# A change to a kernel

A Trainium2 kernel in Tile. Each change is traced through the code before it is run; then its result is given, and at the end why.

## The inputs

From the reference program:

~~~python
D_MODEL = 1024
BATCH = 1
SEQ = 1024
DEPTH = 2
CTX_LEN = 256
GRID_W = 64
D_MIX = D_MODEL
D_SSD = D_MIX // 2
SSD_HEAD_DIM = 64
SSD_HEADS = D_SSD // SSD_HEAD_DIM
SSD_GROUPS = 2
SSD_HPG = SSD_HEADS // SSD_GROUPS
SSD_STATE = 128
SSD_CONV = 3
SSD_CHUNK = 128
D_S5 = D_MIX - D_SSD
S5_CH = 16
S5_GROUPS = D_S5 // S5_CH
S5_STATE = 64
FFN_CONV = 3
D_FF = 2816
XBC_DIM = D_SSD + 2 * SSD_GROUPS * SSD_STATE
D_PROJ = D_SSD + XBC_DIM + 2 * SSD_HEADS + D_S5
NORM_EPS = 1e-6
kernel_name = 'hybrid_bidir_ssd_s5_flow_block'
~~~

The reference program's inputs, by name, type and shape:

~~~text
x: float32 [1, 1024, 1024]
c: float32 [1, 1024]
ctx: float32 [1, 256, 1024]
c_ctx: float32 [1024]
w_ada: float32 [2, 1024, 6144]
b_ada: float32 [2, 6144]
g_pre_mix: float32 [2, 1024]
g_post_mix: float32 [2, 1024]
g_pre_ffn: float32 [2, 1024]
g_post_ffn: float32 [2, 1024]
w_in: float32 [2, 1024, 2064]
ssd_conv_w: float32 [2, 3, 1024]
ssd_conv_b: float32 [2, 1024]
ssd_dt_bias: float32 [2, 2, 8]
ssd_a_log: float32 [2, 2, 8]
ssd_d: float32 [2, 8]
ssd_norm_g: float32 [2, 512]
s5_a_re: float32 [2, 2, 32, 64]
s5_a_im: float32 [2, 2, 32, 64]
s5_log_dt: float32 [2, 2, 32]
s5_b_re: float32 [2, 32, 64, 16]
s5_b_im: float32 [2, 32, 64, 16]
s5_c_re: float32 [2, 32, 16, 64]
s5_c_im: float32 [2, 32, 16, 64]
s5_d: float32 [2, 512]
s5_glu_w: float32 [2, 512, 512]
s5_glu_b: float32 [2, 512]
w_out: float32 [2, 1024, 1024]
ffn_w_up: float32 [2, 1024, 5632]
ffn_conv_w: float32 [2, 3, 5632]
ffn_conv_b: float32 [2, 5632]
ffn_w_down: float32 [2, 2816, 1024]
~~~

## The kernel

This version passes the check below. Parts that the changes do not touch are left out, as marked.

~~~python
import math
from contextlib import ExitStack
import concourse.bass as bass
import concourse.tile as tile
from concourse import mybir
from concourse._compat import with_exitstack
F32 = mybir.dt.float32
F32R = mybir.dt.float32r
I32 = mybir.dt.int32
AF = mybir.ActivationFunctionType
OP = mybir.AluOpType
AX = mybir.AxisListType
P = 128
# ... lines 14 to 16 left out
CTX = 256
TOK = SEQ + CTX
DEPTH = 2
NCH = TOK // P
NG = 32
GP = 16
NS = 64
CH = 16
T8 = 8
GAP = 2
CA = TOK // 8 + GAP
EPS = 1e-6
MAGIC = 12582912.0
HB = 640
# ... lines 31 to 33 left out
def dap(t, offset, dims):
    return bass.AP(tensor=t.tensor, offset=t.offset + offset, ap=[list(d) for d in dims])
class Queue:
    def __init__(self, kern, eng):
        self.kern, self.eng, self.last = kern, eng, None
# ... lines 39 to 47 left out
class Kern:
    def __init__(self, ctx, tc, I, out):
        self.ctx, self.tc, self.nc, self.I, self.out = ctx, tc, tc.nc, I, out
        self.dff = I["ffn_w_down"].shape[1]
        self.pe, self.sp = Queue(self, tc.nc.tensor), Queue(self, tc.nc.sync)
        self.bg, self.fg, self.late, self.flags, self.fgn, self.ytb = [], [], [], set(), 1, 2
    def pools(self):
# ... lines 55 to 62 left out
        self.dram = ctx.enter_context(tc.tile_pool(name="dram", bufs=1, space=bass.MemoryType.DRAM))
    def pool(self, name, bufs=1, **kw):
        return self.tc.tile_pool(name=name, bufs=bufs, reuse_waits="tile", **kw)
    def tick(self, n=1):
        for _ in range(n):
            late, self.late = self.late, []
            for k, f in late:
                if k:
                    self.late.append((k - 1, f))
                else:
                    f()
            for _ in range(self.fgn):
                while self.fg and next(self.fg[0], StopIteration) is StopIteration:
                    self.fg.pop(0)
            while self.bg:
                it = self.bg.pop(0)
                if next(it, StopIteration) is not StopIteration:
                    self.bg.append(it)
                    break
    def defer(self, k, f):
        self.late.append((k, f))
    def flush(self):
        while self.late:
            k, f = self.late.pop(0)
            f()
    def order(self, later, first):
        self.tc.add_manual_dep(later.ins, first.ins.name,
                               mybir.DependencyInfo(mybir.DependencyClass.NoSync, mybir.DependencyReason.DATA),
                               reason="order of a queue")
    def flag(self, name, it):
        self.flags.add(name)
        def run():
            yield from it
            self.flags.discard(name)
        return run()
    def psum(self, name="ps"):
        return self.pss.tile([P, 512], F32, name=name, tag="ps")
    def consts(self):
# ... lines 101 to 112 left out
        self.eye16 = c.tile([P, CH], F32, name="eye16")
        nc.vector.tensor_reduce(self.eye16, self.ident.rearrange("p (b c) -> p c b", c=CH), axis=AX.X, op=OP.add)
        self.sel = c.tile([P, 32], F32, name="sel")
        nc.vector.tensor_reduce(self.sel, self.ident.rearrange("p (j r) -> p r j", r=32),
                                axis=AX.X, op=OP.add)
    def vexp(self, out, x, shape, pool=None):
        nc, v = self.nc, self.nc.vector
        pool = pool or self.tiny
        mk = lambda n, dt=F32: pool.tile(list(shape), dt, name=n)
# ... lines 122 to 140 left out
    def sincos(self, s, c, x, shape):
        nc, v = self.nc, self.nc.vector
        mk = lambda n: self.tiny.tile(list(shape), F32, name=n)
# ... lines 144 to 153 left out
        for cc in (c2, c3, rest):
            v.scalar_tensor_tensor(r, k, -cc, r, op0=OP.mult, op1=OP.add)
# ... lines 156 to 184 left out
    def s5_tables(self, l, pool, pa):
        nc, I = self.nc, self.I
# ... lines 187 to 189 left out
        cN = pool.tile([P, 2, GP, CH], F32, name="cN")
        bb = pool.tile([P, 2, 2, GP, CH], F32, name="bb")
        dcol = pool.tile([P, 4], F32, name="dcol")
        if True:
            if True:
                rows = pa.tile([32, 4, P], F32, name="rows", tag="big", bufs=2)
                self.sp.dma_start(rows[:, 0], dap(I["s5_a_re"], l * 2 * NG * NS, [[P, 32], [1, P]]))
                self.sp.dma_start(rows[:, 1], dap(I["s5_a_im"], l * 2 * NG * NS, [[P, 32], [1, P]]))
                ldt = pa.tile([32, 2], F32, name="ldt")
                self.sp.dma_start(ldt, dap(I["s5_log_dt"], l * 2 * NG, [[2, 32], [1, 2]]))
                crow = pa.tile([P, 2, 4, NS], F32, name="crow", tag="big", bufs=2)
                for j, nm in enumerate(("s5_c_re", "s5_c_im")):
                    self.sp.dma_start(crow[:, j], dap(I[nm], l * NG * CH * NS, [[NS, P], [P * NS, 4], [1, NS]]))
                drow = pa.tile([4, P], F32, name="drow")
                self.sp.dma_start(drow, dap(I["s5_d"], l * 512, [[P, 4], [1, P]]))
# ... lines 205 to 207 left out
                for j in range(2):
                    v.tensor_tensor(rows[:, 2 + j].rearrange("p (a n) -> p a n", a=2),
                                    rows[:, j].rearrange("p (a n) -> p a n", a=2),
                                    step.unsqueeze(2).to_broadcast([32, 2, NS]), op=OP.mult)
                yield
                ps = self.psum()
# ... lines 214 to 217 left out
                for j in range(2):
                    ps = self.psum()
                    for b4 in range(4):
                        for h in range(2):
                            self.pe.matmul(ps[h * NS:(h + 1) * NS, b4 * P:(b4 + 1) * P], crow[:, j, b4], self.ident,
                                             start=True, stop=True, tile_position=(0, h * NS))
                    for h in range(2):
                        pp = slice(h * NS, (h + 1) * NS)
                        nc.scalar.copy(cN[pp, j], ps[pp].rearrange("p (g a c) -> p g a c", a=2, c=CH)[:, :, h])
                ps = self.psum()
                self.pe.transpose(ps[:, :4], drow, self.ident[:4, :4])
                v.tensor_copy(dcol, ps[:, :4])
                brow = pa.tile([P, 2, GP, CH], F32, name="brow", tag="big", bufs=2)
                for j, nm in enumerate(("s5_b_re", "s5_b_im")):
                    self.sp.dma_start(brow[:, j], dap(I[nm], l * NG * NS * CH, [[CH, P], [2 * NS * CH, GP], [1, CH]]))
# ... lines 233 to 244 left out
                for a, b0, n in ((1, 1, 1), (2, 1, 2), (4, 1, 4)):
                    o = slice(a + b0, a + b0 + n)
                    bs = slice(b0, b0 + n)
# ... lines 248 to 257 left out
                v.tensor_scalar(nr[:, 3], nl[:, 1], -1.0, None, op0=OP.mult)
                self.cmul(v, fr[:, 0], fr[:, 1], nr[:, 0], pw[:, 1, 1], nl[:, 0], nr[:, 3], t1[:, 0], t2[:, 0])
                v.tensor_tensor(fr, fr, nr[:, 2:3].to_broadcast([P, 2, 32]), op=OP.mult)
                yield
                u1 = pa.tile([P, GP, CH], F32, name="u1")
                u2 = pa.tile([P, GP, CH], F32, name="u2")
                for d in range(2):
                    fb = lambda j: fr[:, j, d * GP:(d + 1) * GP].unsqueeze(2).to_broadcast([P, GP, CH])
                    self.cmul(v, bb[:, 0, d], bb[:, 1, d], fb(0), fb(1), brow[:, 0], brow[:, 1], u1, u2)
                sq = pa.tile([P, 2, 32], F32, name="sq")
                l8 = pw[:, 0, 8], pw[:, 1, 8]
                self.cmul(v, sq[:, 0], sq[:, 1], *l8, *l8, t1[:, 0], t2[:, 0])
                for i, (re, im) in enumerate((l8, (sq[:, 0], sq[:, 1]))):
                    v.tensor_copy(lam[:, i, 0], re)
# ... lines 272 to 278 stand in the diff
        a = par[0][:, j, 0:n, dg:dg + G]
        if rev:
            a = a[:, ::-1]
        return a.rearrange("p k g -> p g k").unsqueeze(3).to_broadcast([P, G, n, CH])
    def s5_tabw(self, l, T, par, pool, engs):
        nc = self.nc
        pw, cN, bb, dcol = par
        G = 2
        def put(w, gs, d):
            ps = self.psum()
            for g in range(G):
                for j in range(2):
                    self.pe.transpose(ps[:, (2 * g + j) * P:(2 * g + j + 1) * P],
                                        w[j][:, g].rearrange("p k c -> p (k c)"), self.ident)
            ws = pool.tile([P, G, 2 * P], F32, name="ws")
            nc.scalar.copy(ws.rearrange("p g n -> p (g n)"), ps)
            self.defer(1, lambda: self.sp.dma_start(T["wt"][:, gs, d].rearrange("p g j n -> p g (j n)"), ws))
        for e in range(GP // G):
            for d in range(2):
                gs = slice(G * e, G * e + G)
                dg = d * GP + G * e
                w = [pool.tile([P, G, 8, CH], F32, name=f"w{j}", bufs=2) for j in range(2)]
                m = [pool.tile([P, G, 8, CH], F32, name=f"m{d}{j}") for j in range(2)]
                bq = lambda j: bb[:, j, d, gs].unsqueeze(2).to_broadcast([P, G, 8, CH])
                self.cmul(engs[d], w[0], w[1], self.s5_powers(par, 0, 8, d == 0, dg, G),
                          self.s5_powers(par, 1, 8, d == 0, dg, G), bq(0), bq(1), m[0], m[1])
                self.defer(0, lambda w=w, gs=gs, d=d: put(w, gs, d))
                yield
# ... lines 307 to 313 stand in the diff
        for bd in bds:
            nc.gpsimd.memset(bd, 0.0)
# ... lines 316 to 325 stand in the diff
                for j in range(2):
                    self.pe.matmul(pk[32 * i:32 * i + 32, :P],
                                     bds[d][:, j, i].rearrange("p a c -> p (a c)"),
                                     cc[j][:, g, k0:k0 + 8].rearrange("p k c -> p (k c)"),
                                     start=j == 0, stop=j == 1, tile_position=(0, 32 * i))
        def fold(pk, kks, q, d):
            pkv = pk[:, :P].rearrange("p (k c) -> p k c", c=CH)
            if d == 0:
                v.tensor_copy(kks[:, 7:15], pkv)
                v.scalar_tensor_tensor(kks[:, 7], self.eye16, dcol[:, q:q + 1], kks[:, 7], op0=OP.mult, op1=OP.add)
            else:
                v.tensor_copy(kks[:, 0:7], pkv[:, 0:7])
                v.tensor_tensor(kks[:, 7], pkv[:, 7], kks[:, 7], op=OP.add)
                self.defer(1, lambda: self.sp.dma_start(dap(kk, q * P * 240, [[240, P], [1, 240]]),
                                                        kks.rearrange("p k c -> p (k c)")))
        for q in range(4):
            kks = pool.tile([P, 15, CH], F32, name="kks")
            for d in range(2):
                eng = engs[d]
                for h in range(2):
                    pp = slice(h * NS, (h + 1) * NS)
                    nc.scalar.copy(bds[d][pp, :, :, h, :], bb[pp, :, d, 4 * q:4 * q + 4])
                pk = self.psum()
                for e in range(2):
                    g0 = 4 * q + G * e
                    gs = slice(g0, g0 + G)
                    dg = d * GP + g0
                    m = [pool.tile([P, G, 9, CH], F32, name=f"m{j}") for j in range(2)]
                    cc = [pool.tile([P, G, 9, CH], F32, name=f"w{j}", bufs=2) for j in range(2)]
                    cq = lambda j: cN[:, j, gs].unsqueeze(2).to_broadcast([P, G, 9, CH])
                    self.cmul(eng, cc[0], cc[1], self.s5_powers(par, 0, 9, d == 1, dg, G),
                              self.s5_powers(par, 1, 9, d == 1, dg, G), cq(0), cq(1), m[0], m[1])
                    eng.tensor_scalar(cc[1], cc[1], -1.0, None, op0=OP.mult)
                    self.defer(0, lambda cc=cc, pk=pk, d=d, g0=g0, e=e: put(cc, pk, d, g0, e))
                    if e == 1:
                        self.defer(0, lambda pk=pk, kks=kks, q=q, d=d: fold(pk, kks, q, d))
                    yield
# ... lines 363 to 369 stand in the diff
        for t in range(T8):
            self.sp.dma_start(U[t * CH:(t + 1) * CH],
                                   dap(ud, (m * P * T8 + t) * CA, [[T8 * CA, CH], [CH * T8 * CA, 8], [1, CA]]))
        self.defer(3, lambda: self.sp.dma_start(ut[:, 8 * m:8 * m + 8], U))
        return U
    def s5_inputs(self, T, m, U, X, pool):
        nc = self.nc
        for g in range(4 * m, 4 * m + 4):
            W = pool.tile([P, 2, 2, P], F32, name="tabW", bufs=2)
            self.sp.dma_start(W, T["wt"][:, g])
            for d in range(2):
                ps = self.psum()
                pv = ps[:, :2 * CA].rearrange("p (j c) -> p j c", j=2)
                for j in range(2):
                    for h in range(2):
                        self.pe.matmul(pv[h * NS:(h + 1) * NS, j], W[:, d, j, h * NS:(h + 1) * NS],
                                         U[:, 2 * (g % 4) + h], start=True, stop=True, tile_position=(0, h * NS))
                nc.scalar.copy(X[:, :, d * GP + g, 1 - d:1 - d + CA], pv)
        for d in range(2):
            self.s5_pairs(T, X, d, m, False)
    def s5_pairs(self, T, X, d, m, post, pool=None):
        v = self.nc.vector
        cs, n = CA + 1, CA // 2
        o = (d * GP + 4 * m) * cs
        a, b = ((0, 1), (2, 1))[d] if post else ((1, 2), (1, 0))[d]
        def col(c, swap=False):
            return bass.AP(tensor=X.tensor, offset=X.offset + o + c + (32 * cs if swap else 0),
                           ap=[list(X.ap[0]), [-32 * cs if swap else 32 * cs, 2], [cs, 4], [2, n]])
        lam = T["lam"][:, 0, :, d * GP + 4 * m:d * GP + 4 * m + 4].unsqueeze(3)
        lm = [lam[:, 0:1].to_broadcast([P, 2, 4, n]), lam[:, 1:3].to_broadcast([P, 2, 4, n])]
        t = pool.tile([P, 2, 4, n], F32, name="sp") if post else \
            self.wp.tile([P, 2, 4, n], F32, name="sp", tag="adaw", bufs=1)
# ... lines 402 to 404 left out
    def s5_scan(self, T, X, pool):
        v = self.nc.vector
        cs = CA + 1
        def col(cf, cb, swap=False):
            return bass.AP(tensor=X.tensor, offset=X.offset + cf + (32 * cs if swap else 0),
                           ap=[list(X.ap[0]), [-32 * cs if swap else 32 * cs, 2], [GP * cs + cb - cf, 2], [cs, GP]])
        lam = T["lam"][:, 1].rearrange("p r (d g) -> p r d g", d=2)
        lm = lam[:, 0:1].to_broadcast([P, 2, 2, GP]), lam[:, 1:3]
        nc_ = CTX // T8
        for s in range(CA // 2 - GAP // 2):
            if s == 0:
                continue
            if s < nc_ // 2:
                cf, cb = 2 * s + 2, nc_ - 2 - 2 * s
            else:
                cf = 2 * s + GAP + 2
                cb = CA - 2 - (2 * s - nc_)
            if s == nc_ // 2:
                v.tensor_copy(X[:, :, 0:GP, nc_ + GAP], X[:, :, 0:GP, nc_])
                v.tensor_copy(X[:, :, GP:, CA], X[:, :, GP:, 0])
            cur = col(cf, cb)
            t1 = pool.tile([P, 2, 2, GP], F32, name="sc1", bufs=2)
            t2 = pool.tile([P, 2, 2, GP], F32, name="sc2", bufs=2)
            v.tensor_tensor(t1, col(cf - 2, cb + 2), lm[0], op=OP.mult)
            v.tensor_tensor(t2, col(cf - 2, cb + 2, True), lm[1], op=OP.mult)
# ... lines 430 to 479 stand in the diff
        v = nc.vector
        pr = self.prs[l] = {}
        rows = par.tile([P, P], F32, name="rows", tag="rows", bufs=1)
        segs = [("b_ada", 48), ("g_pre_mix", 8), ("g_post_mix", 8), ("g_pre_ffn", 8), ("g_post_ffn", 8),
                ("ssd_conv_w", 24), ("ssd_conv_b", 8), ("s5_glu_b", 4), ("ssd_norm_g", 4)]
        r = 0
        off = {}
        for nm, n in segs:
            q.dma_start(rows[r:r + n], dap(I[nm], l * n * P, [[P, n], [1, P]]))
            off[nm] = r
            r += n
        yield
        ps = self.psum()
        self.pe.transpose(ps[:, :r], rows[:r], self.ident[:r, :r])
# ... lines 494 to 499 left out
        for i in range(2):
            fr = par.tile([P, P], F32, name="frows", tag="rows", bufs=1)
            n = 2 * nt
            if i == 0:
                q.dma_start(fr[:n], dap(I["ffn_conv_w"], l * 3 * nt * P, [[P, n], [1, P]]))
            else:
                q.dma_start(fr[:nt], dap(I["ffn_conv_w"], (l * 3 + 2) * nt * P, [[P, nt], [1, P]]))
                q.dma_start(fr[nt:n], dap(I["ffn_conv_b"], l * nt * P, [[P, nt], [1, P]]))
            yield
            ps = self.psum()
# ... lines 510 to 514 left out
        q.dma_start(small[:, 0:16], dap(I["ssd_dt_bias"], l * 16, [[0, P], [1, 16]]))
        q.dma_start(small[:, 16:32], dap(I["ssd_a_log"], l * 16, [[0, P], [1, 16]]))
        for h in range(2):
            q.dma_start(small[h * 64:(h + 1) * 64, 32:36], dap(I["ssd_d"], l * 8 + h, [[0, 64], [2, 4]]))
# ... lines 519 to 525 left out
    def cond(self):
        nc, v = self.nc, self.nc.vector
        rows = self.wp.tile([16, P], F32, name="crows", tag="raw")
        self.sp.dma_start(rows[0:8], dap(self.I["c"], 0, [[P, 8], [1, P]]))
        self.sp.dma_start(rows[8:16], dap(self.I["c_ctx"], 0, [[P, 8], [1, P]]))
        ps = self.psum()
# ... lines 532 to 536 left out
    def ada(self, l, pr, blocks, tags, ahead, gap=0):
# ... lines 538 to 543 left out
        raws, ps = {}, None
        for n in range(len(todo) + ahead):
            if n < len(todo):
# ... lines 547 to 549 left out
                self.sp.dma_start(raws[n], dap(w, (l * D + k2 * 2 * P) * 6 * D + blocks[i] * 512,
                                               [[6 * D, P], [P * 6 * D, 2], [1, 512]]))
            if n >= ahead:
                i, k2 = todo[n - ahead]
                raw = raws.pop(n - ahead)
                if ps is None:
                    ps = self.psum()
                for kk in range(2):
                    k = 2 * k2 + kk
                    j = k % 4
                    self.pe.matmul(ps[32 * j:32 * j + 32], self.cv[:, k, 30 - 2 * i:62 - 2 * i], raw[:, kk],
                                   start=i == 0 and k < 4, stop=i == nb - 1 and k >= 4, tile_position=(0, 32 * j))
            for _ in range(1 + gap):
                yield
        sb = self.wp.tile([P, 512], F32, name="adas", tag="adaw", bufs=1)
        nc.scalar.copy(sb, ps)
        yield
        ps = self.psum()
# ... lines 568 to 570 left out
        c0 = 4 * blocks[0]
        v.tensor_tensor(pr["ada"][:, c0:c0 + 4 * nb].rearrange("p (i j) r -> p i j r", j=4),
                        ps[:, :4 * m].rearrange("p (j i r) -> p i j r", j=4, r=2),
                        pr["b_ada"][:, c0:c0 + 4 * nb].rearrange("p (i j) -> p i j", j=4).unsqueeze(3)
# ... lines 575 to 590 left out
    def split(self, src, nk, n=P, eng=None):
# ... lines 592 to 596 left out
        self.sp.last = nc.sync.dma_start(raw[:, :m].rearrange("p (k n) -> p k n", n=n), src)
        nc.scalar.copy(hi[:, :m], raw[:, :m])
# ... lines 599 to 601 left out
    def mm3(self, ps, w, a, sl, first=True, last=True):
        mm = self.nc.tensor.matmul
        whi, wlo = w
        for k, (ahi, alo) in enumerate(a):
            mm(ps, whi[:, k], ahi[:, sl], start=first and k == 0, stop=False)
            mm(ps, whi[:, k], alo[:, sl], start=False, stop=False)
            i = mm(ps, wlo[:, k], ahi[:, sl], start=False, stop=last and k == len(a) - 1)
        self.pe.last = i
    def unit(self, n, dt=F32, name="un"):
        return self.act.tile([P, UN], dt, name=name, tag="act")[:, :n]
    def stats(self, xs, n, pool, bufs=3):
# ... lines 613 to 622 left out
        ps = self.psum()
# ... lines 624 to 629 left out
        for j0 in range(0, nt, 4):
            m = min(4, nt - j0)
            ps = self.psum()
# ... lines 633 to 635 left out
            nc.scalar.copy(R[:, j0 * P:(j0 + m) * P], ps[:, :m * P])
        return R
    def segs(self, t0, n):
        c = max(0, min(CTX - t0, n))
        return [(slice(a, b), r) for a, b, r in ((0, c, 1), (c, n, 0)) if a < b]
    def prenorm(self, xs, blk, R, A, B, out, pool):
        nc, v = self.nc, self.nc.vector
        t0, n, _ = blk
# ... lines 644 to 650 left out
    def split_act(self, t, n):
        hi, lo = self.unit(n, F32R, "ahi"), self.unit(n, F32R, "alo")
        self.nc.scalar.copy(hi, t)
        self.nc.vector.tensor_tensor(lo, t, hi.bitcast(F32), op=OP.subtract)
        return hi, lo
    def postnorm(self, xs, blk, G, pool, save):
        nc, v = self.nc, self.nc.vector
        t0, n, _ = blk
        R = yield from self.stats(xs, n, pool)
        for k in range(KT):
# ... lines 661 to 663 left out
            for sl, r in self.segs(t0, n):
                v.scalar_tensor_tensor(xs[k][:, sl], xs[k][:, sl], G[:, k, r:r + 1], xk[:, sl], op0=OP.mult, op1=OP.add)
# ... lines 666 to 668 left out
    def load_block(self, blk, pool):
        nc = self.nc
        t0, n, _ = blk
# ... lines 672 to 684 left out
    def save_block(self, xs, blk):
        t0, n, _ = blk
        for k in range(KT):
            self.sp.dma_start(self.xd[:, k, t0:t0 + n], xs[k])
    def store_out(self, xs, blk, pool):
        nc = self.nc
        t0, n, _ = blk
# ... lines 692 to 700 left out
    def win(self, l, c0, n=P):
# ... lines 702 to 711 left out
        for b, (c0, nc_) in enumerate(((0, HB // T8 + GAP), (HB // T8 + GAP, HB // T8))):
# ... lines 713 to 731 left out
        for _, t0, n, ps in self.proj((dhi, dlo), H, parts):
            h = t0 // HB
            nc.scalar.copy(dtT[64 * h:64 * h + 64, t0 - h * HB:t0 - h * HB + n], ps[:64])
    def proj_z(self, l, H, m, w, parts, xbc, pool, tanh=False):
        nc = self.nc
        for _, t0, n, ps in self.proj(w, H, parts):
            zb = pool.tile([P, 384], F32, name="zb", tag="cvt", bufs=2)[:, :n]
            if tanh:
                zt = pool.tile([P, 384], F32, name="zt")[:, :n]
                nc.scalar.activation(zt, ps, AF.Tanh, scale=0.5)
                nc.scalar.activation(zb, ps, AF.Copy, scale=0.5)
                nc.vector.scalar_tensor_tensor(zb, zt, 1.0, zb, op0=OP.add, op1=OP.mult)
            else:
                nc.scalar.activation(zb, ps, AF.Silu)
            self.defer(0, lambda t0=t0, n=n, zb=zb: self.sp.dma_start(xbc[m, :, t0:t0 + n], zb))
            yield
# ... lines 748 to 807 left out
        for c0, m, pv in pvs:
# ... lines 809 to 827 left out
        ps = self.psum()
# ... lines 829 to 834 left out
        ps = self.psum()
# ... lines 836 to 846 left out
        ps = self.psum()
# ... lines 848 to 853 left out
        S.update(te=g(te), etot=g(etot), lcum=g(lcum))
# ... lines 855 to 863 left out
        ps = self.psum()
# ... lines 865 to 868 left out
    def ssd_state(self, cs, S, xbc, dr, pool):
        nc = self.nc
        XB, XT, XE = {}, {}, {}
        hb = None
        for t in range(len(cs) + 3):
            if t < len(cs):
                c = cs[t]
                XB[t] = pool.tile([P, 6, P], F32, name="xb", bufs=2)
                self.sp.dma_start(XB[t], xbc[4:10, :, c * P:(c + 1) * P].rearrange("m p t -> p m t"))
            t -= 1
            if 0 <= t < len(cs):
                c, xb = cs[t], XB.pop(t)
                xt = XT[t] = pool.tile([P, 768], F32, name="xs", bufs=3)
                ps = self.psum()
                for i in range(4):
                    self.pe.transpose(ps[:, i * P:(i + 1) * P], xb[:, i], self.ident)
                nc.scalar.copy(xt[:, :512], ps)
                ps = self.psum()
                for i in range(2):
                    self.pe.transpose(ps[:, i * P:(i + 1) * P], xb[:, 4 + i], self.ident)
                nc.scalar.copy(xt[:, 512:], ps[:, :2 * P])
                if c != 2:
                    XE[t] = self.ssd_xe(xt[:, :512], c, 1, S, pool)
            t -= 1
            if 0 <= t < len(cs):
                c, xt = cs[t], XT.pop(t)
                self.sp.dma_start(dr["xt"][c], xt)
                if c != 2:
                    hb = self.ssd_chain(self.ssd_sum(xt[:, 512:], XE.pop(t)), hb, c, 1, S, pool, "hb")
                    self.defer(1, lambda c=c, hb=hb: self.sp.dma_start(dr["hb"][c], hb))
            yield
# ... lines 900 to 915 left out
    def ssd_loads(self, c, dr, xbc, out, pool):
        nc = self.nc
        C = dict(c=c)
        C["xt"] = pool.tile([P, 768], F32, name="xso", bufs=3)
        self.sp.dma_start(C["xt"], dr["xt"][c])
        if out:
# ... lines 922 to 926 left out
            C["bc"] = pool.tile([P, 4, P], F32, name="bc", bufs=3)
            self.last = self.sp.dma_start(C["bc"], xbc[8:12, :, c * P:(c + 1) * P].rearrange("m p t -> p m t"))
        return C
    def ssd_first(self, C, hf, S, xbc, dr, pool):
# ... lines 931 to 935 left out
        if "R" in C:
            C["xf"] = pool.tile([P, 4, P], F32, name="xf", bufs=2)
            self.sp.dma_start(C["xf"], xbc[4:8, :, c * P:(c + 1) * P].rearrange("m p t -> p m t"))
            C["hb"] = None
            if c != 1:
                C["hb"] = pool.tile([P, 512], F32, name="hbl", bufs=2)
                self.sp.dma_start(C["hb"], dr["hb"][0 if c == NCH - 1 else c + 1])
            cb = self.psum()
            for g in range(2):
                self.pe.matmul(cb[:, g * P:(g + 1) * P], C["bc"][:, g], C["bc"][:, 2 + g], start=True, stop=True)
            C["ec"] = []
            for d, hp in ((0, C["hf"]), (1, C["hb"])):
                R = C["R"][d]
# ... lines 949 to 952 left out
                for h in range(8):
                    v.scalar_tensor_tensor(R[:, h], R[:, h], S["lcum"][:, c, d, h:h + 1], self.mask[:, d],
                                             op0=OP.subtract, op1=OP.min)
                nc.scalar.activation(R, R, AF.Exp)
                C["ec"].append(ec)
        if "R" in C:
            M, E = C["R"]
# ... lines 960 to 964 left out
    def ssd_second(self, C, pr, yp, pool):
        nc, v = self.nc, self.nc.vector
        M, xs, bc = C["R"][0], C["xt"], C["bc"]
        yd = self.psum()
        for h in range(8):
            o = (h % 2) * 64
            self.pe.matmul(yd[o:o + 64, (h // 2) * P:(h // 2 + 1) * P], xs[:, h * 64:(h + 1) * 64], M[:, h],
                             start=True, stop=True, tile_position=(0, o))
        v4 = lambda a: a.rearrange("p (k t) -> p k t", k=4)
        Y = pool.tile([P, 4, P], F32, name="Y", tag="yt", bufs=self.ytb)
        nc.gpsimd.tensor_tensor(Y, C["xf"], pr["dcol"].unsqueeze(2).to_broadcast([P, 4, P]), op=OP.mult)
        v.tensor_tensor(Y, v4(yd), Y, op=OP.add)
        off = [(hp, ec) for hp, ec in zip((C["hf"], C["hb"]), C["ec"]) if hp is not None]
        for hp, ec in off:
            yo = self.psum()
# ... lines 980 to 983 left out
            v.tensor_tensor(yp if hp is off[-1][0] else Y, Y, ec, op=OP.add)
    def ssd_norm(self, yp, tok, xbc, Y, blks, pr, pool):
        v = self.nc.vector
        z = pool.tile([P, 4, 2 * P], F32, name="z", bufs=1)
        self.sp.dma_start(z, xbc[0:4, :, tok:tok + 2 * P].rearrange("m p t -> p m t"))
        yield
        self.nc.gpsimd.tensor_tensor(yp, yp, z, op=OP.mult)
        R = yield from self.stats([yp[:, k] for k in range(4)], 2 * P, pool, 2)
        for b, (t0, n, _) in enumerate(blks):
# ... lines 993 to 995 left out
            sl = slice(a - tok, e - tok)
            for k in range(4):
                v.scalar_tensor_tensor(Y[b][k][:, a - t0:e - t0], yp[:, k, sl], pr["ssd_norm_g"][:, k:k + 1], R[:, sl],
                                       op0=OP.mult, op1=OP.mult)
    def s5_gate(self, l, yd, t0, segs, pieces, Y, pr):
        nc, v = self.nc, self.nc.vector
        tot = sum(n for _, n in segs)
        G, GS = [], []
        for k in range(4):
            g = self.unit(tot, name="g5")
            for o, n in segs:
                c0 = (t0 + o) // T8 + (GAP if t0 + o >= CTX else 0)
                self.sp.dma_start(g[:, o:o + n].rearrange("p (t c) -> p t c", t=T8),
                                  yd[k * P:(k + 1) * P, :, c0:c0 + n // T8])
            G.append(g)
        yield
        for k in range(4):
            nc.scalar.activation(G[k], G[k], AF.Gelu_apprx_tanh)
            GS.append(self.split_act(G[k], tot))
        yield
        for m in range(4):
            w = self.split(dap(self.I["s5_glu_w"], l * 512 * 512 + m * P, [[512, P], [P * 512, 4], [1, P]]), 4, eng=nc.gpsimd)
            s = self.unit(tot, name="sg")
            for si, o, n in pieces:
                ps = self.psm.tile([P, 512], F32, name="mm")[:, :n]
                self.mm3(ps, w, GS, slice(o, o + n))
                nc.scalar.activation(s[:, o:o + n], ps, AF.Tanh, bias=pr["hglu_b"][:, m:m + 1], scale=0.5)
                v.scalar_tensor_tensor(s[:, o:o + n], s[:, o:o + n], 1.0, G[m][:, o:o + n], op0=OP.add, op1=OP.mult)
            for o, n in segs:
                nc.scalar.activation(Y[4 + m][:, o:o + n].rearrange("p (c t) -> p c t", t=T8),
                                     s[:, o:o + n].rearrange("p (t c) -> p c t", t=T8), AF.Copy, scale=0.5)
            yield
    def wout(self, l, blk, y, new, mt):
        nc = self.nc
        a = [self.split_act(y[k], blk[1]) for k in range(KT)]
        for m in range(KT):
            w = self.split(dap(self.I["w_out"], l * D * D + m * P, [[D, P], [P * D, KT], [1, P]]), KT)
            out = new()
            mt.append(out)
            for o, n in blk[2]:
                ps = self.psm.tile([P, 512], F32, name="mm")[:, :n]
                self.mm3(ps, w, a, slice(o, o + n))
                nc.scalar.copy(out[:, o:o + n], ps)
            yield
    def ffn(self, l, blk, h2, new, pr, pool, ng):
# ... lines 1041 to 1047 left out
        for i in range(ng):
            e = j + (nt - j) // (ng - i)
            groups.append(list(range(j, e)))
            j = e
        def up_tile(j):
            half = []
            for s in range(2):
                ft = s * nt + j
                w = self.split(dap(self.I["ffn_w_up"], l * D * F + ft * P, [[F, P], [P * F, KT], [1, P]]), KT, eng=nc.gpsimd if s or l else None)
                c = pool.tile([P, n], F32, name="fc", bufs=self.fcb)
                for o, m in pieces:
                    row = CTX if t0 + o < CTX else 64
                    ps = self.psm.tile([P, 512], F32, name="mm")[:, :m]
                    self.mm3(ps, w, h2, slice(o, o + m))
# ... lines 1062 to 1064 left out
                    pv = ps.rearrange("p (r w) -> p r w", w=row)
                    v.scalar_tensor_tensor(cr[:, :, 1:], pv[:, :, :row - 1], f[0][:, ft:ft + 1], cr[:, :, 1:],
                                           op0=OP.mult, op1=OP.add)
                    v.scalar_tensor_tensor(cr[:, :, :row - 1], pv[:, :, 1:], f[2][:, ft:ft + 1], cr[:, :, :row - 1],
                                           op0=OP.mult, op1=OP.add)
                half.append(c)
                self.tick()
# ... lines 1072 to 1074 left out
            nc.scalar.copy(g[:, 0], half[0])
            v.tensor_tensor(g[:, 1], half[0], g[:, 0].bitcast(F32), op=OP.subtract)
            return g[:, 0], g[:, 1]
        G, acc = {}, []
        for gi, grp in enumerate(groups):
            for j in grp:
                if j not in G:
                    G[j] = up_tile(j)
            if gi + 1 < ng:
                j = groups[gi + 1][0]
                G[j] = up_tile(j)
            for m in range(KT):
                w = self.split(dap(self.I["ffn_w_down"], (l * self.dff + grp[0] * P) * D + m * P,
# ... lines 1088 to 1090 left out
                self.tick()
                for o, c in pieces:
                    ps = self.psm.tile([P, 512], F32, name="mm")[:, :c]
                    self.mm3(ps, w, [G[j] for j in grp], slice(o, o + c))
                    if gi == 0:
                        nc.scalar.copy(acc[m][:, o:o + c], ps)
# ... lines 1097 to 1099 left out
    def mods(self, l, cbs, which, par=False, gap=0):
        if par:
            yield from self.params(l, self.sp)
        yield from self.ada(l, self.prs[l], cbs, ("adaw",), 1, gap)
        for w in which:
            self.modvec(self.prs[l], w)
    def chain(self, l, blk, mt, out, pool):
        pr = self.prs[l]
        yield from self.postnorm(mt, blk, pr["G1"], pool, True)
        R = yield from self.stats(mt, blk[1], pool)
        yield from self.prenorm(mt, blk, R, pr["A2"], pr["ada"][:, 24:32], out, pool)
    def s5_setup(self, l, side, engw, engc):
        pt = self.stack.enter_context(self.pool(f"tp{l}", side=side))
        with self.pool(f"s5a{l}", side=side) as pa:
            tp = yield from self.s5_tables(l, pt, pa)
        yield from self.s5_wtab(l, tp, side, engw)
        yield from self.s5_ctab(l, tp, side, engc)
    def s5_wtab(self, l, tp, side, eng):
        with self.pool(f"s5w{l}", side=side) as pb:
            yield from self.s5_tabw(l, self.T[l], tp, pb, eng)
            for _ in range(4):
                yield
    def s5_ctab(self, l, tp, side, eng):
        with self.pool(f"s5c{l}", side=side) as pb:
            yield from self.s5_tabc(l, self.T[l], tp, pb, eng)
    def open_keep(self, l):
        es = ExitStack()
        return es, es.enter_context(self.pool(f"keep{l}", side="right"))
    def layer(self, l, H):
        nc, dr = self.nc, self.dram
        pr = self.prs[l]
        last = l == DEPTH - 1
        g = nc.gpsimd
# ... lines 1133 to 1139 stand in the diff
                  cum=dr.tile([NCH * 16, P], F32, name=f"cum{l}"))
        p0, p1 = [[(b, o, n) for o, n in BLK0[b][2]] for b in range(2)]
        pz = [(0, CTX, HB - CTX)] + p1 if last else p0 + p1
        halo = self.par.tile([P, 8, 2], F32, name="halo")
        lefts, es = ExitStack(), ExitStack()
        rights, keep = self.open_keep(l) if l else self.keep0
        S = {}
        with self.pool(f"in{l}", side="right") as pool:
            conv = lambda i, p, pp=None: self.proj_conv(l, H, i, p, xbc, pr, halo, pool, pp)
            for i in range(4):
                conv(i, p0)
            if l:
                while self.fg:
                    self.tick()
                self.flush()
                self.before.close()
            self.fgn = 1
            px = lefts.enter_context(self.pool(f"X{l}"))
            X = px.tile([P, 2, 32, CA + 1], F32, name="X")
            T = self.T[l]
            dtT = self.unit(HB, name="dtT")
            with self.pool(f"u{l}") as pu:
                load = lambda m: self.s5_load(m, ud, ut, pu)
                put = lambda m, U: self.s5_inputs(T, m, U, X, pu)
                u = lambda m: self.proj_u(l, H, m, p0 + p1, ud, pool, g)
                u(0)
                u(1)
                U = [load(0)]
                u(2)
                while "tabw" in self.flags:
                    self.tick()
                put(0, U[0])
                U.append(load(1))
                u(3)
                put(1, U[1])
                U.append(load(2))
                self.proj_dt(l, H, p0 + p1, dtT)
                put(2, U[2])
                U.append(load(3))
                conv(4, p0 + p1)
                put(3, U[3])
                self.flush()
            nc.gpsimd.memset(X[:, :, 0:GP, 0], 0.0)
            def recur():
                yield from self.s5_scan(T, X, px)
                for d in range(2):
                    for m in range(4):
                        self.s5_pairs(T, X, d, m, True, post)
                        yield
            scan = recur()
            def go(n):
                for _ in range(n):
                    next(scan, None)
            post = lefts.enter_context(self.pool(f"sp{l}"))
            with self.pool(f"cp{l}") as pp, self.pool(f"pre{l}") as p2:
                sg = self.ssd_pre(dtT, pr, ds["cum"], keep, p2, S)
                next(sg)
                for i, p in ((5, p0 + p1), (6, pz), (7, pz)):
                    go(10)
                    conv(i, p, pp)
                    next(sg, None)
            while "tabs" in self.flags:
                self.tick()
            self.flush()
        if l == 0:
            self.tabs.close()
        with self.pool(f"inb{l}", side="right") as pool:
            with self.pool(f"cq{l}", 2) as pp:
                for i in range(4):
                    go(10)
# ... lines 1210 to 1230 stand in the diff
        self.fgn = 1
        Y, mt = [], []
        def work():
            with self.pool(f"zb{l}") as p2:
                for m in (2, 3):
                    yield from self.proj_z(l, H, m, wz(m), pz, xbc, p2, True)
# ... lines 1237 to 1244 stand in the diff
        bg = work()
        def fill(it, n):
            for _ in range(n):
                next(it, None)
        pl = pool
        pool = rights.enter_context(self.pool(f"ssd{l}", side="right"))
        self.ytb = 3
        hf, norms = None, []
        for t in range(NCH + 2):
            if t + 1 < NCH and t + 1 not in C:
                C[t + 1] = self.ssd_loads(t + 1, ds, xbc, t + 1 >= first, pl)
            if t < NCH:
                hf = self.ssd_first(C[t], hf, S, xbc, ds, pool)
            for i in norms:
                next(i, None)
            c = t - 1
            if first <= c < NCH:
                if c % 2 == 0:
                    yp = pool.tile([P, 4, 2 * P], F32, name="yp", bufs=2)
                self.ssd_second(C[c], pr, yp[:, :, (c % 2) * P:(c % 2 + 1) * P], pool)
                if c % 2:
                    norms.append(self.ssd_norm(yp, (c - 1) * P, xbc, Y, blks, pr, pool))
                    next(norms[-1])
# ... lines 1268 to 1274 stand in the diff
        rights.close()
        pn = es.enter_context(self.pool(f"n{l}", 3))
        pm = es.enter_context(self.pool(f"m{l}", 8))
        new = lambda: pm.tile([P, blks[0][1]], F32, name="acc")
        mt1, H2 = [], [[], []]
        it, ch = self.wout(l, blks[1], Y[1], new, mt1), self.chain(l, blks[0], mt, H2[0], pn)
        for _ in range(7):
            fill(it, 1)
            fill(ch, 3)
        for i in (it, ch):
            fill(i, 100)
        self.before = es
        self.stack = fs = ExitStack()
        pg = fs.enter_context(self.pool(f"f{l}", 2))
        self.fgn = 2
        self.fg = [self.chain(l, blks[1], mt1, H2[1], pn)]
        if not last:
            self.bg += [self.flag("A1", self.mods(1, range(4), ("A1",), True)),
                        self.s5_setup(1, "right", (g, g), (g, g))]
        self.fcb = 4 if last else 3
        H = [[], []]
        def finish(b, acc):
            blk = blks[b]
            yield from self.postnorm(acc, blk, pr["G2"], pn, not last)
            if last:
                yield from self.store_out(acc, blk, pn)
            else:
                R = yield from self.stats(acc, blk[1], pn)
                yield from self.prenorm(acc, blk, R, self.prs[1]["A1"], self.prs[1]["ada"], H[b], pn)
        for b, blk in enumerate(blks):
            acc = self.ffn(l, blk, H2[b], new, pr, pg, 3 if last else 5)
            if not last:
                while "A1" in self.flags:
                    self.tick()
                if b == 0:
                    self.bg.append(self.mods(1, range(4, 12), ("G1", "A2", "G2")))
            self.fg.append(finish(b, acc))
        while self.bg or last and self.fg:
            self.tick()
        self.flush()
        fs.close()
        return H
    def run(self):
# ... lines 1318 to 1320 left out
        self.xd = self.dram.tile([P, KT, TOK], F32, name="xd")
        self.prs = [None] * 2
        self.T = [None] * 2
        H = [[], []]
# ... lines 1325 to 1327 left out
        pt = self.tabs.enter_context(self.pool("tp0", side="right"))
        def run(it):
            try:
                while True:
# ... lines 1332 to 1334 left out
        with self.pool("r0", side="right") as pool, self.pool("nr0", 3, side="right") as p2, self.pool("s5a0") as pa:
# ... lines 1336 to 1340 left out
            for _ in range(8):
                next(it)
            next(par)
            st = self.stats(xt, HB, p2)
            next(st)
            for _ in range(3):
                next(it)
            next(st)
            for _ in range(3):
                next(it)
            R = run(st)
# ... lines 1352 to 1354 left out
            run(self.prenorm(xt, BLK0[0], R, *a, H[0], p2))
# ... lines 1356 to 1358 left out
            st = self.stats(xt1, HB, p2)
            next(st)
            run(par)
            next(tb)
            R = run(st)
            tp = run(tb)
            run(self.prenorm(xt1, BLK0[1], R, *a, H[1], p2))
            self.save_block(xt, BLK0[0])
            self.save_block(xt1, BLK0[1])
        tabc = self.flag("tabs", self.s5_ctab(0, tp, "right", (g, v)))
        def tabw():
            yield from self.s5_wtab(0, tp, "right", (g, v))
            self.fg.append(tabc)
        self.fg = [self.flag("tabw", tabw())]
        self.bg = [self.mods(0, range(4, 12), ("G1", "A2", "G2"), False, 1)]
        for l in range(DEPTH):
            H = self.layer(l, H)
        self.before.close()
# ... lines 1377 to 1384 left out
def kernel(**inputs):
# ... lines 1386 to 1388 left out
    from concourse import mybir as _mybir
    from concourse.bass_utils import run_bass_kernel_spmd as _run
# ... lines 1391 to 1404 left out
~~~

## The check

Each version is built for the chip and then run in the instruction-level simulator with its race detector on. The run must end, and the outputs must be finite and agree with the reference within bounds. A version can fail by a data race, a semaphore race, a deadlock, NaN or inf, wrong values, a read of memory that it has not written, or a refusal by the build. The simulator fills memory that was never written with NaN and refuses most reads of bytes that still belong to an earlier tile. Tile gives a tile its slot at its first write; tiles of one tag take their slots in the order in which the code first writes them, while other ready work may be reordered; a deadlock over slots is found when the kernel is built.

## Change 1, to the kernel above

~~~diff
--- before.py
+++ after.py
@@ -272,7 +272,8 @@
                     v.tensor_scalar(lam[:, i, 1], im, -1.0, None, op0=OP.mult)
                     v.tensor_copy(lam[:, i, 2], im)
         T = dict(lam=lam, wt=self.dram.tile([P, GP, 2, 2, P], F32, name=f"wt{l}"),
-                 ct=self.dram.tile([P, NG, 3 * P], F32, name=f"ct{l}"))
+                 ct=self.dram.tile([P, GP, 2, 2, P], F32, name=f"ct{l}"),
+                 kt=self.dram.tile([P, NG, P], F32, name=f"kt{l}"))
         self.T[l] = T
         return pw, cN, bb, dcol
     def s5_powers(self, par, j, n, rev, dg, G):
@@ -307,7 +308,6 @@
     def s5_tabc(self, l, T, par, pool, engs):
         nc, v = self.nc, self.nc.vector
         pw, cN, bb, dcol = par
-        ct = T["ct"]
         kk = self.dram.tile([NG, CH, 15 * CH], F32, name=f"kk{l}")
         G = 2
         bds = [pool.tile([P, 2, 4, 2, CH], F32, name=f"bd{d}") for d in range(2)]
@@ -316,10 +316,8 @@
         def put(cc, pk, d, g0, e):
             k1 = 0 if d else 1
             for j in range(2):
-                for h in range(2):
-                    self.sp.dma_start(dap(ct, (j * NS * NG + 2 * g0 + h) * 3 * P + d * P,
-                                          [[NG * 3 * P, NS], [2 * 3 * P, G], [1, P]]),
-                                      cc[j][h * NS:(h + 1) * NS, :, k1:k1 + 8].rearrange("p g k c -> p g (k c)"))
+                self.sp.dma_start(T["ct"][:, g0:g0 + G, j, d],
+                                  cc[j][:, :, k1:k1 + 8].rearrange("p g k c -> p g (k c)"))
             k0 = 1 if d else 0
             for g in range(G):
                 i = G * e + g
@@ -363,7 +361,7 @@
         for _ in range(4):
             yield
         for s in range(T8):
-            self.sp.dma_start(ct[s * CH:(s + 1) * CH, :, 2 * P:],
+            self.sp.dma_start(T["kt"][s * CH:(s + 1) * CH],
                               dap(kk, (7 - s) * CH, [[240, CH], [240 * CH, NG], [1, P]]))
     def s5_load(self, m, ud, ut, pool):
         U = pool.tile([P, 8, CA], F32, name="U8", bufs=2)
@@ -430,50 +428,44 @@
             v.tensor_tensor(cur, cur, t1, op=OP.add)
             v.tensor_tensor(cur, cur, t2, op=OP.add)
             yield
-    def s5_save(self, X, xh, d):
-        tail = self.sp.tail
-        for h in range(2):
-            for j in range(2):
-                i = self.sp.dma_start(xh[:, h, j * NS:(j + 1) * NS, d].rearrange("g n c -> n g c"),
-                                      X[h * NS:(h + 1) * NS, j, d * GP:(d + 1) * GP, d:d + CA])
-                self.order(i, tail)
-    def s5_out(self, T, ut, xh, yd, pool, c0=0):
+    def s5_out(self, T, X, ut, yd, pool, c0=0):
         nc = self.nc
         n = CA - c0
         L = {}
-        for q in range(GP + 2):
-            if q < GP:
-                C = self.unit(4 * P, name="tabC").rearrange("p (g d m) -> p g d m", g=2, d=2)
-                self.sp.dma_start(C.rearrange("p g d m -> p g (d m)"), T["ct"][:, 2 * q:2 * q + 2, :2 * P])
-                if q % 2 == 0:
-                    K = self.unit(4 * P, name="tabK").rearrange("p (g m) -> p g m", g=4)
-                    self.sp.dma_start(K, T["ct"][:, 2 * q:2 * q + 4, 2 * P:])
-                    U = self.unit(4 * CA, name="U4").rearrange("p (g c) -> p g c", c=CA)
-                    self.sp.dma_start(U, ut[:, 2 * q:2 * q + 4])
-                H = self.unit(4 * CA, name="H").rearrange("p (h d c) -> p h d c", h=2, d=2)
-                self.sp.dma_start(H, xh[q].rearrange("h n d c -> n h d c"))
-                L[q] = C, K, U, H
-            q -= 2
-            if q < 0:
+        for i in range(GP // 2 + 1):
+            if i < GP // 2:
+                C = pool.tile([P, 2, 2, 2, P], F32, name="tabC", bufs=2)
+                self.sp.dma_start(C, T["ct"][:, 2 * i:2 * i + 2])
+                K = pool.tile([P, 4, P], F32, name="tabK", bufs=2)
+                self.sp.dma_start(K, T["kt"][:, 4 * i:4 * i + 4])
+                U = pool.tile([P, 4, CA], F32, name="U4", bufs=2)
+                self.sp.dma_start(U, ut[:, 4 * i:4 * i + 4])
+                L[i] = C, K, U
+            if i == 0:
                 yield
                 continue
-            C_, K_, U_, H_ = L.pop(q)
-            if q % 4 == 0:
+            i -= 1
+            C_, K_, U_ = L.pop(i)
+            if i % 2 == 0:
                 Y = pool.tile([P, 8, CA], F32, name="Y8")
-            r = 2 * (q % 2)
-            ps = self.psum()
-            pv = ps[:, :2 * CA].rearrange("p (j c) -> p j c", j=2)
+            pv = [self.psum()[:, :2 * CA].rearrange("p (j c) -> p j c", j=2) for _ in range(2)]
+            for q in range(2):
+                for h in range(2):
+                    self.pe.matmul(pv[h][:, q, c0:], K_[:, 2 * q + h], U_[:, 2 * q + h, c0:], start=True, stop=False)
+                for d in range(2):
+                    for j in range(2):
+                        for h in range(2):
+                            pp = slice(h * NS, (h + 1) * NS)
+                            self.pe.matmul(pv[h][:, q, c0:], C_[pp, q, j, d], X[pp, j, d * GP + 2 * i + q, d + c0:d + CA],
+                                           start=False, stop=d + j == 2, tile_position=(h * NS, 0))
+            r = 4 * (i % 2)
             for h in range(2):
-                self.pe.matmul(pv[:, h, c0:], K_[:, r + h], U_[:, r + h, c0:], start=True, stop=False)
-                for d in range(2):
-                    self.pe.matmul(pv[:, h, c0:], C_[:, h, d], H_[:, h, d, c0:], start=False, stop=d == 1)
-            r = 2 * (q % 4)
-            nc.scalar.copy(Y[:, r:r + 2, c0:], pv[:, :, c0:])
-            if q % 4 == 3:
+                nc.scalar.copy(Y[:, r + h:r + 4:2, c0:], pv[h][:, :, c0:])
+            if i % 2:
                 for t in range(T8):
-                    self.sp.dma_start(dap(yd, ((q // 4) * P * T8 + t) * CA + c0,
-                                          [[T8 * CA, CH], [CH * T8 * CA, 8], [1, n]]),
-                                      Y[t * CH:(t + 1) * CH, :, c0:])
+                    self.defer(0, lambda i=i, t=t, Y=Y: self.sp.dma_start(
+                        dap(yd, ((i // 2) * P * T8 + t) * CA + c0, [[T8 * CA, CH], [CH * T8 * CA, 8], [1, n]]),
+                        Y[t * CH:(t + 1) * CH, :, c0:]))
             yield
     def params(self, l, q):
         nc, I, par = self.nc, self.I, self.par
@@ -1133,7 +1125,6 @@
         blks = BLK1 if last else BLK0
         ud = dr.tile([512, T8, CA], F32, name=f"ud{l}")
         yd = dr.tile([512, T8, CA], F32, name=f"yd{l}")
-        xh = dr.tile([GP, 2, P, 2, CA], F32, name=f"xh{l}")
         ut = dr.tile([P, NG, CA], F32, name=f"ut{l}")
         xbc = dr.tile([12, P, TOK], F32, name=f"xbc{l}")
         ds = dict(xt=dr.tile([NCH, P, 768], F32, name=f"xt{l}"), hb=dr.tile([NCH, P, 512], F32, name=f"hb{l}"),
@@ -1210,21 +1201,26 @@
                     conv(i, p1, pp)
             go(200)
         wz = lambda m: self.split(self.win(l, m * P), KT, eng=g)
-        with self.pool(f"za{l}", side="right") as pool, self.pool(f"st{l}") as p3:
-            self.ytb = 3
+        with self.pool(f"za{l}", side="right") as pool:
             ws = [wz(0), wz(1)]
-            st = self.ssd_state([1, 0] + list(range(NCH - 1, 1, -1)), S, xbc, ds, p3)
-            self.fg, self.fgn = [st], 2
-            for _ in self.proj_z(l, H, 0, ws[0], pz, xbc, pool):
-                pass
-            for d in range(2):
-                self.s5_save(X, xh, d)
-            for _ in self.proj_z(l, H, 1, ws[1], pz, xbc, pool):
-                pass
-            while self.fg:
-                self.tick()
-            self.flush()
-        lefts.close()
+            with self.pool(f"so{l}") as p2:
+                self.fg = [self.s5_out(T, X, ut, yd, p2, CTX // T8 + GAP if last else 0)]
+                self.fgn = 2
+                for _ in self.proj_z(l, H, 0, ws[0], pz, xbc, pool):
+                    pass
+                while self.fg:
+                    self.tick()
+                self.flush()
+            lefts.close()
+            with self.pool(f"st{l}") as p3:
+                self.ytb = 3
+                self.fg = [self.ssd_state([1, 0] + list(range(NCH - 1, 1, -1)), S, xbc, ds, p3)]
+                self.fgn = 2
+                for _ in self.proj_z(l, H, 1, ws[1], pz, xbc, pool):
+                    pass
+                while self.fg:
+                    self.tick()
+                self.flush()
         pool = rights.enter_context(self.pool(f"ssda{l}", side="right"))
         first = 0 if not last else 2
         C = {c: self.ssd_loads(c, ds, xbc, c >= first, pool) for c in range(first + 2)}
@@ -1237,8 +1233,6 @@
                 self.flush()
             for _, n, _ in blks:
                 Y.append([self.unit(n, name="Y") for _ in range(KT)])
-            with self.pool(f"so{l}") as p2:
-                yield from self.s5_out(T, ut, xh, yd, p2, CTX // T8 + GAP if last else 0)
             for b, (t0, n, ps) in enumerate(blks):
                 sg = ps if b == 0 else [(0, n)]
                 yield from self.s5_gate(l, yd, t0, sg, [(0, o, c) for o, c in ps], Y[b], pr)
@@ -1268,7 +1262,7 @@
             if t == 9:
                 fill(bg, 100)
                 bg = self.wout(l, blks[0], Y[0], lambda: self.unit(blks[0][1], name="mt"), mt)
-            fill(bg, (4, 5, 5, 5, 4, 4, 4, 4, 4, 3, 3, 2)[t])
+            fill(bg, (4, 5, 2, 2, 2, 2, 2, 2, 2, 3, 3, 2)[t])
         for i in norms:
             fill(i, 5)
         fill(bg, 100)
~~~

### Trace

1. Hunks in order.
 - `s5_tables`: `ct` becomes `[P, GP, 2, 2, P]`; a new `kt` is `[P, NG, P]`.
 - `s5_tabc`: the `ct` alias goes; `put` issues one DMA per `j` over 128 partitions; the last eight DMAs write `T["kt"]`.
 - `s5_save` and `xh` go. `s5_out` takes `X` directly, has pool tags `tabC`, `tabK`, `U4`, `Y8`, two PSUM tiles per trip, row-tiled matmuls, and deferred stores.
 - `layer`: `s5_out` runs beside `proj_z(0)`, then `lefts.close()`, then `ssd_state` beside `proj_z(1)`; `work()` loses `s5_out`; the fill counts shrink.

2. Table layout. `put` stores `cc[j][(h n), g, k1:k1+8]` to `T["ct"][:, g0:g0+G, j, d]`, so `ct[(h n), g, j, d, (k c)]`. Source and destination are both `[128, 2, 128]`. The negation of `cc[1]` is written before the deferred `put`, so the signed value is stored. `C = pool.tile([P, 2, 2, 2, P])` loads groups `2i, 2i+1` as `[p, q, j, d, m]`, matching `C_[pp, q, j, d]`. Both sides are one contiguous run of 1024 elements per partition; the Trainium skill states no dimension limit this meets.

3. `kt`: each `s` writes 16 partitions by 32 by 128, and s = 0..7 covers all 128 partitions. `K` takes groups `4i..4i+3`; group 2g+h with g = 2i+q is entry `2q+h`, which is the index used. `U4` reads the same groups of `ut`. Every byte has a writer under the new name.

4. State operand. The removed save took `X[h*NS.., j, d*GP+g, d:d+CA]`, and the old matmul started at `c0` within it. The new operand is `X[pp, j, d*GP+2i+q, d+c0:d+CA]`, the same columns. Column 0 for d=0 is covered by `memset(X[:, :, 0:GP, 0], 0.0)`; column CA for d=1 by the scan's copy to `X[:, :, GP:, CA]`. Contraction over (h, j, n) is now split into two K=64 matmuls per d, and `C_[pp]` and `X[pp]` start on the same partition, 0 or 64, which agrees with `tile_position=(h * NS, 0)`.

5. Do the row tiles collide in a bank? The skill's PSUM page says different row tiles must not write one bank at once. Row tile 0 writes only `pv[0]`, row tile 64 only `pv[1]`, and each is its own `[P, 512]` fp32 tile, one whole bank. The K matmuls use all 128 rows, so they share array rows with either half and are not a disjoint row tile; matmuls also complete in program order. No conflicting pair remains.

6. Accumulation. In `pv[h]`: K for q=0 with start, four C matmuls, then K for q=1 with start. That second start clears the bank's bits, but group q=0 has already taken its last add (`stop=d + j == 2`, so d=1, j=1), and its data stays. Width is 2·162 = 324 of 512. One group is open per bank at a time.

7. Output index. i=0: r=0, h=0 writes entries 0, 2 and h=1 writes 1, 3. i=1: r=4, entries 4, 6 and 5, 7. Entry is r+2q+h, the old `2*(g%4)+h`. The last, i=7, stores to block `7//2 = 3`. Shapes are `[128, 2, n]` on both sides. The ScalarE copies read PSUM and write fp32 SBUF, which is legal.

8. `Y8` has one slot, while stores are deferred and `fgn = 2`. Tick 1 runs loop trips 0 and 1 (processing i=0); tick 2 processes i=1, defers eight stores, then i=2 makes a new Y and writes its copies before those stores are issued. Is this a cycle? The i=2 copies need the i=1 stores complete. Ahead of the stores on `sp` stand the i=3 loads, which need the slots of i=1, freed by matmuls already queued. The stores themselves need only the copies of i=0 and i=1. PE matmuls of i=2 need two PSUM slots, whose earlier users do not wait on the new Y. Copies on ScalarE have no manual order, so other ready ScalarE work can go ahead. The edge runs one way, and tick 3 emits the stores before its own trips. `ws` in `put` of `s5_tabw` has the same shape: single slot, its store deferred past the next copy. The `pss` slot count is left out; two at once are needed here.

9. Last trip. i=7's stores are emitted by the next tick or by `self.flush()`, which precedes the end of pool `so` and `lefts.close()`. `so` sits over `X` on the left and closes first. `st` opens only after, on the freed side.

10. Space: `tabC` 8192, `tabK` 4096, `U4` 5184, `Y8` 5184, together 22656 bytes over X. Before, `st` stood there with at least 6144 + 9216 plus the hidden `xe` and `hb` tiles. The total cannot be formed; `act` units are no longer taken by `s5_out`.

11. Fill counts. With four pieces (two blocks of 640, each piece at most 384), `proj_z` for m=2, 3 yields 8 times at l=0. Fills 4+5 = 9 at t=0, 1 pass the flush and build `Y`. The first `ssd_norm`, at t=2, reads `xbc[0:4]` after all z stores are emitted. Gates need 12 more yields; t=2..8 gives 14, and `fill(bg, 100)` at t=9 drains the rest. At l=1 three pieces give 6 yields, and the first norm comes at t=4. The gate now starts earlier; its `yd` reads follow the flushed stores, and the DRAM tile carries that dependency. For `last`, `c0` = 34, and columns from 34 are exactly those written.

12. Act slots with the earlier gate: by the ninth fill, `H` has had its last user, and the 16 `Y`, 4 `G` and 8 split units plus `sg` have the same membership as before, without the C/K/U/H units among them. Nothing new holds a slot.

13. Weighing: no fault was found. The riskiest new access is the two row tiles accumulating side by side, closed by `pv[h]` being separate PSUM tiles; second is the single `Y8` slot, closed by the one-way dependency of step 8. Left-side space and the `pss` count remain unseen. The forecast is that the version passes.

Verdict before the run: it passes the check (chance of passing: 82 in 100).

### Result

The version passed the check.

## Why change 1 passed

A near version failed with a data race:

~~~text
PsumBankConflict: PSUM bank conflict (core 0): PE WRITE(ps_4383) and the earlier PE WRITE(ps_4383) both use PSUM bank 7, partitions 0-31, and nothing orders them: the earlier instruction is PE instruction #1918 and engine PE is only synchronized with PE instructions through #1863. PSUM collision: two Tensor Engine matmuls from different row tiles (stationary operands at SBUF partitions 0 and 64, tiling mode 64x128) write the same PSUM bank quadrant (partitions 0-127 and 0-127) without ordering. The PE array runs different row tiles of one tiling mode concurrently; on trn2 this is NRT error 1004 (PSUM_COLLISION) at 4 or more fp32 columns per matmul and silently wrong sums at 1-2 columns.
[cut]
~~~

From that version to this one (the hunks that bear on the fault; one other is left out):

~~~diff
--- before.py
+++ after.py
@@ -433,37 +433,37 @@
         n = CA - c0
         L = {}
-        for q in range(GP + 2):
-            if q < GP:
-                C = pool.tile([P, 2, 2, P], F32, name="tabC", bufs=3)
-                self.sp.dma_start(C, T["ct"][:, q])
-                if q % 2 == 0:
-                    K = pool.tile([P, 4, P], F32, name="tabK", bufs=2)
-                    self.sp.dma_start(K, T["kt"][:, 2 * q:2 * q + 4])
-                    U = pool.tile([P, 4, CA], F32, name="U4", bufs=2)
-                    self.sp.dma_start(U, ut[:, 2 * q:2 * q + 4])
-                L[q] = C, K, U
-            if q < 2:
+        for i in range(GP // 2 + 1):
+            if i < GP // 2:
+                C = pool.tile([P, 2, 2, 2, P], F32, name="tabC", bufs=2)
+                self.sp.dma_start(C, T["ct"][:, 2 * i:2 * i + 2])
+                K = pool.tile([P, 4, P], F32, name="tabK", bufs=2)
+                self.sp.dma_start(K, T["kt"][:, 4 * i:4 * i + 4])
+                U = pool.tile([P, 4, CA], F32, name="U4", bufs=2)
+                self.sp.dma_start(U, ut[:, 4 * i:4 * i + 4])
+                L[i] = C, K, U
+            if i == 0:
                 yield
                 continue
-            q -= 2
-            Cq, Kq, Uq = L.pop(q)
-            if q % 4 == 0:
+            i -= 1
+            C_, K_, U_ = L.pop(i)
+            if i % 2 == 0:
                 Y = pool.tile([P, 8, CA], F32, name="Y8")
-            r = 2 * (q % 2)
-            ps = self.psum()
-            pv = ps[:, :2 * CA].rearrange("p (j c) -> p j c", j=2)
-            for h in range(2):
-                self.pe.matmul(pv[:, h, c0:], Kq[:, r + h], Uq[:, r + h, c0:], start=True, stop=False)
-                pp = slice(h * NS, (h + 1) * NS)
+            pv = [self.psum()[:, :2 * CA].rearrange("p (j c) -> p j c", j=2) for _ in range(2)]
+            for q in range(2):
+                for h in range(2):
+                    self.pe.matmul(pv[h][:, q, c0:], K_[:, 2 * q + h], U_[:, 2 * q + h, c0:], start=True, stop=False)
                 for d in range(2):
                     for j in range(2):
-                        self.pe.matmul(pv[:, h, c0:], Cq[pp, j, d], X[pp, j, d * GP + q, d + c0:d + CA],
-                                       start=False, stop=d + j == 2, tile_position=(h * NS, 0))
-            r = 2 * (q % 4)
-            nc.scalar.copy(Y[:, r:r + 2, c0:], pv[:, :, c0:])
-            if q % 4 == 3:
+                        for h in range(2):
+                            pp = slice(h * NS, (h + 1) * NS)
+                            self.pe.matmul(pv[h][:, q, c0:], C_[pp, q, j, d], X[pp, j, d * GP + 2 * i + q, d + c0:d + CA],
+                                           start=False, stop=d + j == 2, tile_position=(h * NS, 0))
+            r = 4 * (i % 2)
+            for h in range(2):
+                nc.scalar.copy(Y[:, r + h:r + 4:2, c0:], pv[h][:, :, c0:])
+            if i % 2:
                 for t in range(T8):
-                    self.defer(0, lambda q=q, t=t, Y=Y: self.sp.dma_start(
-                        dap(yd, ((q // 4) * P * T8 + t) * CA + c0, [[T8 * CA, CH], [CH * T8 * CA, 8], [1, n]]),
+                    self.defer(0, lambda i=i, t=t, Y=Y: self.sp.dma_start(
+                        dap(yd, ((i // 2) * P * T8 + t) * CA + c0, [[T8 * CA, CH], [CH * T8 * CA, 8], [1, n]]),
                         Y[t * CH:(t + 1) * CH, :, c0:]))
             yield
~~~

The riskiest place is the placing of the state products of `h=0` and `h=1` in two different 64-row tiles, `tile_position=(h * NS, 0)`. The Trainium skill's PSUM page forbids different row tiles in one bank at the same time and leaves the ordering to software. The line that keeps this is `pv = [self.psum()[:, :2 * CA].rearrange("p (j c) -> p j c", j=2) for _ in range(2)]`. Row tile 0 writes only `pv[0]` and row tile 64 only `pv[1]`, each a whole `[P, 512]` fp32 bank.

The near version made one `ps = self.psum()` per group and chose `pv[:, h, c0:]` by `h`. Columns differed, but both row tiles wrote one bank. Its message names just that: stationary operands at partitions 0 and 64, mode 64x128, both on `ps_4383`, bank 7. The earlier instruction is #1918, and PE is synchronized only through #1863. The pair is likely an `h=0` and an `h=1` state matmul.

The K matmul issued between them did not count as an order for the checker; whether it would protect a chip is not run.

Accumulation holds as well. In each `pv[h]`, group `q=0` takes its last add (`d=1, j=1`) before the `start=True` of `q=1`, so the cleared bits cost nothing.

The trace in hindsight. The forecast was right. Step 5 decided it, through separate PSUM tiles. Its added remark that matmuls complete in program order is no protection by itself: the near version issued in order too and was refused.

Step 4 names the contraction "(h, j, n)", but `h` is not summed: for each `h` the sum over `(j, n)` is split into two K=64 matmuls per `d`, both in that `h`'s row tile.

Step 11 miscounts: "Gates need 12 more yields". On its own count of 8 z yields, the ninth fill already reaches the gates' first yield, so 11 of the 12 remain, and 14 fills still suffice. That step also rested on the left-out block pieces and the left-out body of `proj`. Steps 8, 10 and 12 left the PSUM slot count, left-side space and `act` capacity open. The pass settles for the build and simulator that slots and space suffice and that the single `Y8` slot does not deadlock.

To carry over. When full-height matmuls are replaced by matmuls in different row tiles of one tiling mode, check that no two row tiles write the same PSUM bank quadrant, or that a wait or an explicit drain orders the two; disjoint columns of one bank quadrant and issue order on PE are not enough.
